# A change to a kernel

A Trainium2 kernel in Tile for eight cores. Each change is traced through the code before it is run; then its result is given, and at the end why.

## The inputs

From the reference program:

~~~python
D_MODEL = 1024
BATCH = 1
SEQ = 1024
DEPTH = 1
N_META = 16
BLOCK_Q = 128
META_PAD = BLOCK_Q - N_META
ATTN_HEADS = 8
HEAD_DIM = 64
ATTN_WIDTH = ATTN_HEADS * HEAD_DIM
CONV_GROUPS = 8
CONV_WIDTH = 512
CONV_K = 3
D_FF = 2816
NORM_EPS = 1e-6
IN_SPLITS = (ATTN_WIDTH, ATTN_WIDTH, ATTN_WIDTH, ATTN_HEADS,
             CONV_WIDTH, CONV_WIDTH, CONV_WIDTH, D_MODEL, D_MODEL)
IN_COLS = ATTN_WIDTH * 3 + ATTN_HEADS + CONV_WIDTH * 3 + D_MODEL * 2
kernel_name = "hybrid_fox_shortconv_macaron_layer"
_drawn_inputs = setup_float32
def setup_float32(seed: int = 0) -> dict:
    key = jax.random.key(0)
    ks = jax.random.split(key, 24)
    nrm = lambda k, shape, scale: jax.random.normal(k, shape, jnp.float32) * scale
    gain = lambda k: 1.0 + 0.05 * jax.random.normal(k, (DEPTH, D_MODEL), jnp.float32)
    return {
        "x": nrm(ks[0], (BATCH, SEQ, D_MODEL), 1.0),
        "meta_tokens": nrm(ks[1], (N_META, D_MODEL), 1.0),
        "w_in": nrm(ks[2], (DEPTH, D_MODEL, IN_COLS), D_MODEL ** -0.5),
        "b_forget": nrm(ks[3], (DEPTH, ATTN_HEADS), 0.1),
        "conv_w": nrm(ks[4], (DEPTH, CONV_K, CONV_WIDTH), CONV_K ** -0.5),
        "w_attn_branch": nrm(ks[5], (DEPTH, ATTN_WIDTH, D_MODEL), ATTN_WIDTH ** -0.5),
        "w_conv_branch": nrm(ks[6], (DEPTH, CONV_WIDTH, D_MODEL), CONV_WIDTH ** -0.5),
        "w_out": nrm(ks[7], (DEPTH, D_MODEL, D_MODEL), D_MODEL ** -0.5),
        "g_ffn1_pre": gain(ks[8]),
        "g_ffn1_post": gain(ks[9]),
        "w_ffn1_in": nrm(ks[10], (DEPTH, D_MODEL, 2 * D_FF), D_MODEL ** -0.5),
        "w_ffn1_out": nrm(ks[11], (DEPTH, D_FF, D_MODEL), D_FF ** -0.5),
        "g_mix_pre": gain(ks[12]),
        "g_mix_post": gain(ks[13]),
        "g_ffn2_pre": gain(ks[14]),
        "g_ffn2_post": gain(ks[15]),
        "w_ffn2_in": nrm(ks[16], (DEPTH, D_MODEL, 2 * D_FF), D_MODEL ** -0.5),
        "w_ffn2_out": nrm(ks[17], (DEPTH, D_FF, D_MODEL), D_FF ** -0.5),
    }
def setup_float32(seed=0):
    import zlib
    import numpy as np
    out = dict(_drawn_inputs(seed))
    spreads = {}
    factors = {'b_forget': 2.966, 'g_ffn2_post': 3.631}
    for name, (base, spread) in spreads.items():
        noise = np.random.default_rng([zlib.crc32(name.encode()), seed]).standard_normal(out[name].shape)
        drawn = base * np.exp(spread * noise) if base else spread * noise
        out[name] = __import__('jax').numpy.asarray(drawn.astype(out[name].dtype))
    for name, factor in factors.items():
        out[name] = (out[name] * factor).astype(out[name].dtype)
    return out
def setup_inputs():
    return {k: jnp.asarray(v).astype(jnp.bfloat16) for k, v in setup_float32(0).items()}
~~~

## The kernel

This version passes the check below. Parts that the changes do not touch are left out, as marked.

~~~python
import numpy as np
import ml_dtypes
import concourse.bass as bass
from concourse import mybir
from concourse.libnrt import PhysicalAddress, get_dma_mask_from_physical, logical_to_physical_core_id
FP = mybir.dt.float32
BF = mybir.dt.bfloat16
I32 = mybir.dt.int32
ACT = mybir.ActivationFunctionType
OP = mybir.AluOpType
AX = mybir.AxisListType
ET = mybir.EngineType
EPS = 1e-6
D = 1024
FH = 1408
NF = 11
T = 272
CHUNKS = ((0, 2), (2, 5), (5, 8), (8, 11))
class Lz:
    def __init__(self, lt, chain, p, idx, lead=()):
        self.lt, self.chain, self.p, self.idx = lt, chain, p, idx
        self.shape = (p[1] - p[0],) + idx.shape
        self.whole = None
    def __getitem__(self, key):
        key = key if isinstance(key, tuple) else (key,)
        a, b, _ = key[0].indices(self.p[1] - self.p[0])
        return Lz(self.lt, self.chain + (("get", key),), (self.p[0] + a, self.p[0] + b), self.idx[key[1:]] if len(key) > 1 else self.idx)
    def rearrange(self, pat, **sizes):
        lhs, rhs = ([[t.split() for t in (s[1:-1] if s[0] == "(" else s,)][0] for s in _terms(side)] for side in pat.split("->"))
        dims = {}
        for names, n in zip(lhs[1:], self.idx.shape):
            known = int(np.prod([sizes[x] for x in names if x in sizes])) if len(names) > 1 else 1
            for x in names:
                dims[x] = n if len(names) == 1 else sizes.get(x, n // known)
        flat = [x for names in lhs[1:] for x in names]
        order = [x for names in rhs[1:] for x in names]
        idx = self.idx.reshape([dims[x] for x in flat]).transpose([flat.index(x) for x in order])
        idx = idx.reshape([int(np.prod([dims[x] for x in names])) for names in rhs[1:]])
        return Lz(self.lt, self.chain + (("rearrange", (pat,), sizes),), self.p, idx)
    def unsqueeze(self, i):
        return Lz(self.lt, self.chain + (("unsqueeze", (i,), {}),), self.p, np.expand_dims(self.idx, i - 1))
    def to_broadcast(self, shape):
        return Lz(self.lt, self.chain + (("to_broadcast", (shape,), {}),), self.p, np.broadcast_to(self.idx, shape[1:]))
    def bitcast(self, dt):
        return Lz(self.lt, self.chain + (("bitcast", (dt,), {}),), self.p, self.idx)
    def real(self):
        ap = self.lt.tile()
        for c in self.chain:
            ap = ap[c[1]] if c[0] == "get" else getattr(ap, c[0])(*c[1], **c[2])
        return ap
    def dyn(self, start, n):
        z = Lz(self.lt, self.chain + (("get", (slice(0, self.shape[0]), bass.ds(start, n))),), self.p, self.idx[:n])
        z.whole = self.idx
        return z
    def region(self):
        m = np.zeros(self.lt.size, bool)
        m[(self.idx if self.whole is None else self.whole).ravel()] = True
        return self.p, m
def _terms(side):
    out, cur = [], None
    for tok in side.replace("(", " ( ").replace(")", " ) ").split():
        if tok == "(":
            cur = []
        elif tok == ")":
            out.append("(" + " ".join(cur) + ")")
            cur = None
        elif cur is not None:
            cur.append(tok)
        else:
            out.append(tok)
    return out
class LT:
    def __init__(self, rec, pool, shape, dt, name, tag, bufs, psum):
        self.rec, self.pool, self.shape, self.dt, self.name, self.tag, self.bufs, self.psum = rec, pool, list(shape), dt, name, tag, bufs, psum
        self.size = int(np.prod(shape[1:]))
        self.ops, self.hist, self.slot, self.ap = set(), [], None, None
        self.prev = rec.lastin.get(tag) if bufs == 1 else None
        if bufs == 1:
            rec.lastin[tag] = self
    def __getitem__(self, key):
        return Lz(self, (), (0, self.shape[0]), np.arange(self.size).reshape(self.shape[1:]))[key]
    def tile(self):
        if self.ap is None:
            tag = self.tag if self.bufs == 1 else f"{self.tag}_{self.slot or 0}"
            self.ap = self.pool.tile(self.shape, self.dt, name=self.name, tag=tag, bufs=1)
        return self.ap
class Clock:
    TICK, PHASE, NEED = 3.413, 1.72, 3060
    def __init__(self):
        self.n = {}
    def rate(self, k):
        hot = lambda i: self.n.get(i, 0.0) >= self.NEED
        return 0.833e-3 if not hot(k - 1) else 0.513e-3 if hot(k - 2) else 0.417e-3
    def run(self, t, cols, wide, extra, commit=True):
        w = wide / max(cols, 1)
# ... lines 96 to 106 left out
class Op:
    def __init__(self, eng, rec):
        self.eng, self.calls, self.deps, self.users, self.tiles = eng, [], set(), [], []
        self.cols, self.wide, self.extra = 0, 0.0, 0.0
        self.dur, self.lat, self.kind, self.table, self.fin = 0.0, 0.12, None, None, None
        self.alts = None
        self.i = len(rec.ops)
        rec.ops.append(self)
    def choose(self, k):
        if self.alts is not None:
            self.eng, self.calls, self.dur, self.lat, self.table = self.alts[k]
def _lz(v):
    return v[:] if isinstance(v, LT) else v
# ... lines 120 to 135 left out
class Rec:
    def __init__(self):
        self.ops, self.cur, self.lastin = [], None, {}
        self.busy_until = 0.0
    def touch(self, op, v, write):
        v = _lz(v)
        if not isinstance(v, Lz):
            return
        lt = v.lt
        p, m = v.region()
        keep = []
        for o, w, q, k in lt.hist:
            hit = o is not op and (w or write) and q[0] < p[1] and p[0] < q[1] and bool((k & m).any())
            if hit:
                op.deps.add(o)
            if not (hit and write and p[0] <= q[0] and q[1] <= p[1] and not (k & ~m).any()):
                keep.append((o, w, q, k))
        keep.append((op, write, p, m))
        lt.hist = keep
        if op not in lt.ops:
            lt.ops.add(op)
            op.tiles.append(lt)
    def op(self, eng, fn, args, kw):
        o = self.cur if self.cur is not None else Op(eng, self)
        args = [_lz(a) for a in args]
        kw = {k: _lz(v) for k, v in kw.items()}
        o.calls.append((fn, args, kw))
        outs = [args[0]] + ([kw["accum_out"]] if "accum_out" in kw else [])
        ins = args[1:] + [v for k, v in kw.items() if k != "accum_out"]
# ... lines 165 to 179 left out
    def flex(self, *ways):
        o = None
        for eng, calls in ways:
            calls = [(fn, [_lz(a) for a in args], {k: _lz(v) for k, v in kw.items()}) for fn, args, kw in calls]
            if o is None:
                o = Op(eng, self)
                o.alts = []
# ... lines 187 to 195 left out
    def emit(self, eng, fn, args, kw):
        res = lambda v: v.real() if isinstance(v, Lz) else v
        return getattr(eng, fn)(*[res(a) for a in args], **{k: res(v) for k, v in kw.items()})
    def custom(self, eng, kind, go, reads, writes, dur, nbytes=0, lag=0.0):
        o = Op(eng, self)
        o.kind, o.go, o.dur, o.nbytes, o.lag = kind, go, dur, nbytes, lag
        for v in reads:
            self.touch(o, v, False)
        for v in writes:
            self.touch(o, v, True)
        return o
    def preset(self, writes, fin):
        o = Op(None, self)
        for v in writes:
            self.touch(o, v, True)
        o.fin = fin
        return o
    def reserve(self, lt):
        if self.cur not in lt.ops:
            lt.ops.add(self.cur)
            self.cur.tiles.append(lt)
    def group(self, eng="PE"):
        return _Group(self, eng)
    def prepare(self):
        ops = self.ops
        for o in ops:
            o.users = []
        for o in ops:
            for d in o.deps:
                d.users.append(o)
        self.tail = [0.0] * len(ops)
        for o in reversed(ops):
            after = {"send": 1.6, "load": 3.0}.get(o.kind, 0.0)
            self.tail[o.i] = o.dur + o.lat + after + max((self.tail[u.i] for u in o.users), default=0.0)
    def plan(self, order=None, start=1.0):
# ... lines 231 to 233 left out
        held, slot_of, slots = set(), {}, {}
        left, undone = [0] * len(ops), {}
        for o in ops:
            if o.fin is not None:
                fin[o.i] = end[o.i] = o.fin
                held.update(o.tiles)
        for o in ops:
            left[o.i] = sum(fin[d.i] is None for d in o.deps)
            for lt in o.tiles:
                undone[lt] = undone.get(lt, 0) + (fin[o.i] is None)
        ready = {e: [] for e in ("PE", "ACT", "DVE", "POOL", "SP")}
        free = {e: start for e in ready}
        dep_t = [0.0] * len(ops)
        clock, dma, table, out = Clock(), max(start, self.busy_until), 3, []
        loads = [o for o in ops if o.kind == "load" and fin[o.i] is None]
        rest, turn = 0, 0.0
        for o in ops:
            if fin[o.i] is None:
                rest += 1
                dep_t[o.i] = max([d.fin for d in o.deps if d.fin is not None], default=0.0)
                if left[o.i] == 0 and o.kind != "load":
                    ready[o.eng].append(o)
        freed = lambda lt: max((end[x.i] for x in lt.ops), default=0.0)
        def slot_time(o):
            t = 0.0
            for lt in o.tiles:
                if lt in held:
                    continue
                if lt.bufs == 1:
                    if lt.prev is not None:
                        if undone.get(lt.prev, 0):
                            return None
                        t = max(t, freed(lt.prev))
                else:
                    ss = slots.setdefault(lt.tag, [None] * lt.bufs)
                    ts = [0.0 if x is None else freed(x) for x in ss if x is None or not undone[x]]
                    if not ts:
                        return None
                    t = max(t, min(ts))
            return t
        while rest:
            best = None
            ready["SP"] = [o for o in loads[:1] if left[o.i] == 0]
            for e, cand in ready.items() if order is None else ():
                c, lim, fe = [], 1e9, free[e]
                for o in cand:
# ... lines 280 to 282 left out
                    ts = slot_time(o)
                    if ts is None:
                        continue
                    t = max(t, ts)
                    if o.kind == "load":
                        t = max(t, dma - PACE)
                    c.append((t, prio[o.i] - (SWITCH if o.table is not None and table not in o.table else 0.0), o))
                    lim = min(lim, t + 0.04)
                if not c:
                    continue
                t, _, o = max((x for x in c if x[0] <= lim), key=lambda x: x[1])
                if best is None or t < best[0]:
                    best = (t, o, e)
            if order is not None:
                o = ops[order[len(out)] % 10000]
                e = o.eng
                ts = slot_time(o)
                assert left[o.i] == 0 and ts is not None
                best = max(free[e], dep_t[o.i], ts, max(dma - PACE, turn) if o.kind == "load" else 0.0), o, e
            assert best is not None, "no op can be issued"
            t, o, e = best
            i = o.i
            took = []
            for lt in o.tiles:
                if lt not in held:
                    held.add(lt)
                    if lt.bufs > 1:
                        ss = slots[lt.tag]
                        k = min((k for k in range(lt.bufs) if ss[k] is None or not undone[ss[k]]),
                                key=lambda k: 0.0 if ss[k] is None else freed(ss[k]))
                        ss[k] = lt
                        took.append((lt, k))
            dur, fill = o.dur, 0
            if o.table is not None and table not in o.table:
                table = min(o.table)
                dur += 1.3
            if e == "PE":
                turn = t
                if 2 < free[e] < t - 0.5:
                    x = free[e]
                    while x < t - 0.25:
                        x = clock.run(x, 128, 128, 0.003)
                        fill += 1
                dur = clock.run(t, o.cols, o.wide, o.extra) - t
            free[e] = t + dur
            end[i] = fin[i] = t + dur + o.lat
            if o.kind == "load":
                b = max(t + 1.7, dma)
                dma = b + o.nbytes / 330e3
                end[i] = fin[i] = dma + 1.0
                loads.pop(0)
            else:
                if o.kind == "send":
                    b = max(t + 0.6, dma - 0.2)
                    end[i] = fin[i] = b + o.nbytes / 330e3 + 0.8 + o.lag
                    free[e] = fin[i] - 0.2 - o.lag
                ready[e].remove(o)
            out.append((t, o, e, took, fill, dur))
            rest -= 1
            for lt in o.tiles:
                undone[lt] -= 1
            for u in o.users:
                if fin[u.i] is None:
                    left[u.i] -= 1
                    dep_t[u.i] = max(dep_t[u.i], fin[i])
                    if left[u.i] == 0 and u.kind != "load":
                        ready[u.eng].append(u)
        return sorted(out, key=lambda x: x[0])
    def issue(self, out, engines, filler):
        done = []
        for t, o, e, took, fill, dur in out:
            for lt, k in took:
                lt.slot = k
            if o.kind == "load":
                o.go(([i for x, i in done if x <= t] or [None])[-1])
            elif o.kind == "send":
                o.go()
            else:
                for _ in range(fill):
                    filler()
                for fn, args, kw in o.calls:
                    inst = self.emit(engines[e], fn, args, kw)
                if e == "PE":
                    done.append((t + dur, inst))
            if LOG is not None:
                LOG.append((t, o.dur, e, o.calls[0][1][0].lt.name if o.calls else o.kind + " " + o.tiles[-1].name))
    def run(self, engines, filler):
        self.prepare()
        for x in SCHEDULE or ():
            self.ops[x % 10000].choose(x // 10000)
        self.issue(self.plan(SCHEDULE), engines, filler)
class _Group:
    def __init__(self, rec, eng):
        self.rec, self.eng = rec, eng
    def __enter__(self):
        self.rec.cur = Op(self.eng, self.rec)
    def __exit__(self, *a):
        self.rec.cur = None
class Eng:
    def __init__(self, rec, name):
        self._rec, self._name = rec, name
    def __getattr__(self, fn):
        return lambda *a, **k: self._rec.op(self._name, fn, a, k)
PACE = 1.6
ORDER = 0.03
SWITCH = 4.0
SCHEDULE = (
    103, 29, 30, 31, 104, 106, 124, 105, 10123, 134, 108, 107, 10143, 32, 125, 126, 10133, 127, 110, 109, 112, 144, 111, 10128,
    135, 136, 145, 113, 114, 115, 137, 121, 146, 116, 117, 122, 147, 118, 120, 129, 131, 119, 10148, 138, 151, 141, 149, 130,
    139, 140, 10132, 10150, 142, 158, 154, 153, 157, 10152, 238, 159, 160, 161, 237, 239, 169, 240, 250, 155, 156, 163, 170, 166,
    165, 167, 168, 249, 253, 254, 255, 256, 265, 266, 177, 267, 268, 162, 164, 257, 258, 259, 260, 261, 171, 172, 182, 173,
    262, 263, 194, 350, 181, 264, 178, 179, 174, 180, 33, 175, 176, 251, 278, 190, 193, 277, 195, 252, 183, 184, 279, 189,
    245, 242, 186, 196, 269, 280, 204, 34, 191, 192, 241, 243, 244, 185, 274, 197, 187, 188, 199, 205, 200, 206, 10207, 198,
    208, 35, 273, 36, 201, 275, 246, 247, 202, 203, 37, 38, 39, 248, 276, 270, 40, 271, 212, 272, 284, 214, 10213, 281,
    282, 283, 209, 10210, 215, 216, 217, 41, 285, 42, 43, 44, 286, 10287, 211, 288, 218, 289, 219, 220, 222, 221, 297, 294,
    224, 290, 223, 298, 295, 225, 45, 46, 47, 48, 226, 227, 228, 229, 291, 10292, 293, 300, 230, 49, 296, 301, 10231, 233,
    10232, 50, 51, 52, 235, 10234, 10236, 359, 53, 54, 302, 376, 351, 381, 543, 299, 303, 304, 321, 323, 322, 305, 306, 360,
    307, 324, 326, 361, 55, 309, 10325, 327, 362, 363, 383, 328, 365, 382, 545, 56, 10378, 539, 329, 364, 57, 58, 10366, 59,
    60, 61, 549, 308, 62, 10352, 330, 310, 331, 544, 546, 311, 541, 385, 332, 312, 550, 333, 334, 313, 542, 10335, 354, 10353,
    63, 357, 10355, 377, 476, 547, 336, 479, 314, 337, 338, 315, 10356, 339, 340, 10358, 10316, 341, 317, 367, 342, 478, 424, 368,
    369, 370, 10344, 347, 379, 371, 319, 349, 372, 540, 373, 477, 320, 318, 425, 374, 10343, 345, 375, 64, 384, 405, 10348, 388,
    481, 65, 407, 386, 10346, 404, 409, 406, 408, 66, 548, 437, 446, 439, 10480, 410, 411, 414, 413, 412, 389, 387, 416, 415,
    417, 418, 419, 420, 390, 392, 438, 445, 380, 421, 67, 10393, 440, 447, 395, 442, 448, 10391, 422, 402, 426, 10394, 423, 450,
    453, 68, 69, 441, 399, 70, 71, 397, 488, 449, 456, 72, 73, 670, 502, 491, 489, 490, 10396, 74, 427, 428, 482, 10398,
    429, 503, 430, 671, 400, 682, 504, 505, 492, 431, 493, 432, 433, 494, 434, 454, 508, 497, 455, 435, 10401, 526, 506, 10458,
    459, 10460, 436, 75, 76, 77, 78, 79, 10403, 461, 507, 515, 10509, 10499, 683, 527, 457, 10510, 485, 511, 451, 10498, 500, 443,
    462, 516, 528, 529, 532, 680, 10483, 465, 10487, 464, 10486, 80, 674, 466, 463, 517, 495, 10484, 595, 10533, 10534, 535, 551, 467,
    471, 468, 10452, 518, 521, 530, 10512, 10444, 651, 10596, 472, 473, 469, 474, 470, 519, 681, 475, 81, 597, 553, 496, 531, 10522,
    520, 82, 501, 10523, 653, 652, 524, 654, 10536, 552, 615, 513, 554, 655, 10525, 10514, 537, 10538, 555, 656, 83, 84, 85, 86,
    658, 616, 657, 617, 618, 619, 87, 557, 621, 622, 661, 88, 659, 664, 634, 89, 636, 10662, 559, 635, 556, 675, 10665, 637,
    558, 638, 620, 628, 625, 10663, 666, 660, 640, 639, 560, 600, 601, 598, 561, 564, 599, 602, 641, 10667, 644, 10626, 623, 10562,
    563, 629, 605, 642, 647, 565, 10627, 566, 630, 603, 608, 604, 643, 648, 624, 10646, 606, 10645, 676, 611, 649, 610, 10609, 10612,
    567, 569, 684, 90, 607, 10631, 570, 10571, 568, 573, 574, 575, 572, 576, 577, 578, 10650, 613, 10614, 678, 632, 685, 10633, 668,
    10669, 672, 679, 673, 688, 686, 677, 91, 92, 690, 580, 579, 582, 687, 581, 93, 689, 583, 584, 585, 586, 94, 95, 96,
    97, 587, 588, 589, 10590, 10691, 695, 10696, 98, 591, 593, 697, 692, 99, 10592, 594, 693, 694, 100, 735, 731, 726, 738, 727,
    739, 101, 102, 701, 734, 747, 746, 751, 743, 730, 698, 750, 10702, 728, 736, 737, 699, 704, 705, 740, 741, 748, 749, 729,
    732, 755, 706, 707, 742, 766, 703, 754, 759, 758, 733, 752, 708, 767, 775, 763, 700, 709, 711, 710, 10712, 753, 713, 762,
    714, 715, 716, 717, 770, 760, 744, 745, 761, 756, 718, 719, 10721, 10720, 724, 757, 776, 764, 765, 10725, 768, 769, 722, 771,
    777, 10723, 778, 796, 772, 789, 780, 792, 781, 779, 843, 782, 783, 788, 845, 10773, 797, 801, 784, 800, 785, 808, 798, 790,
    799, 812, 821, 10844, 791, 774, 840, 841, 842, 846, 809, 802, 847, 803, 813, 793, 820, 805, 848, 849, 850, 851, 794, 852,
    786, 816, 787, 795, 814, 815, 804, 830, 810, 817, 806, 807, 811, 818, 819, 831, 825, 822, 853, 823, 832, 10833, 826, 827,
    834, 835, 836, 837, 857, 10828, 859, 858, 829, 854, 10855, 10838, 856, 860, 824, 839, 861, 10862, 864, 863, 865, 866, 867, 868,
)
LOG = None
def input_shard_spec():
    return {}
def _core_table():
    tab = np.zeros((8, 7, 8), np.float32)
    for r in range(8):
        g, f = r // 2, r % 2
        for rr in range(8):
            if rr % 2 == f:
                gg = rr // 2
                tab[r, 0, rr] = gg < g
                tab[r, 1, rr] = 1.0
                tab[r, 2, rr] = gg > g
                tab[r, 3, rr] = gg == g - 1
                tab[r, 4, rr] = g == 3 and gg == 3
                tab[r, 5, rr] = gg == g + 1
        tab[r, 6, :] = g == 0
    return tab.reshape(8, 56)
def _masks():
    out = np.zeros((4, 128, 4, 128), np.float32)
    q = np.arange(128)
    for m in range(4):
        for j in range(4):
            if j == m:
                out[m, :, j, :] = np.where(q[None, :] <= q[:, None], 0.0, 1e30)
            elif j > m:
                out[m, :, j, :] = 1e30
    return out.reshape(4, 128, 512).astype(ml_dtypes.bfloat16)
def kernel(tc, ins, outs):
    nc = tc.nc
    out_d = outs[0]
    sp = nc.sync
    rec = Rec()
    pe, act, dve, pool = (Eng(rec, n) for n in ("PE", "ACT", "DVE", "POOL"))
    with (
        tc.sbuf_pool(name="sb", bufs=1) as sb,
        tc.psum_pool(name="ps", bufs=1) as ps,
    ):
        def st(shape, dt, name, tag=None, bufs=1):
            return LT(rec, sb, shape, dt, name, tag or name, bufs, False)
        def now(lt):
            lt.tile()
            return lt
        def pmm(name, shape=(128, 512), dt=FP):
            return LT(rec, ps, shape, dt, name, "b", 7, True)
        top = LT(rec, ps, (128, 512), FP, "top", "t", 1, True)
        pid = sp.partition_id()
        g = sp.snap(pid // 2)
        f = sp.snap(pid % 2)
        fv = nc.vector.snap(nc.vector.partition_id() % 2)
        ident_d = nc.inline_tensor(np.eye(128, dtype=np.float32).astype(ml_dtypes.bfloat16), name="c_ident")
        tri_d = nc.inline_tensor(np.triu(np.ones((128, 128), np.float32)), name="c_tri")
        tab_d = nc.inline_tensor(_core_table(), name="c_tab")
# ... lines 479 to 481 left out
        sp.dma_start(out=xt[0].tile()[:], in_=x_d[bass.ds(g * 128, 128), :])
        sp.dma_start(out=xt[2].tile()[:], in_=ins["meta_tokens"][:, :])
        ident = st([128, 128], BF, "ident")
        nc.scalar.dma_start(out=ident.tile()[:], in_=ident_d[:, :])
        vecs1 = st([8, 128], BF, "vecs1")
        nc.scalar.dma_start(out=vecs1.tile()[:], in_=ins["g_ffn1_pre"][0].rearrange("(k p) -> k p", p=128))
        nc.scalar.preload_act_table(ACT.Sqrt)
        sp.dma_start(out=xt[1].tile()[:], in_=x_d[bass.ds(896 - g * 128, 128), :])
# ... lines 490 to 495 left out
        def dma(dst, src, nbytes):
            if early[0]:
                sp.dma_start(out=dst.real(), in_=src)
                rec.busy_until += nbytes / 330e3
                rec.preset([dst], rec.busy_until + 0.9)
                return
            def go(gate):
                ins_ = sp.dma_start(out=dst.real(), in_=src)
                if gate is not None:
                    tc.add_manual_dep(ins_.ins, gate.ins.name,
                                      mybir.DependencyInfo(mybir.DependencyClass.Sync, mybir.DependencyReason.DATA))
            rec.custom("SP", "load", go, [], [dst], 0.62, nbytes)
        def piece(key, shape, tag, src, part=None):
            def go():
                if key not in W:
                    W[key] = st(shape, BF, "_".join(str(i) for i in key) if isinstance(key, tuple) else key, tag)
                t = W[key][:] if part is None else W[key][:, part]
                n = t.shape[1] if len(t.shape) == 3 else 1
                step = n if early[0] else max(1, n * 1024 // max(1024, int(np.prod(t.shape[1:]))))
                for lo in range(0, n, step):
                    k = slice(lo, min(lo + step, n)) if n > 1 else slice(None)
                    dma(t[:, k], src if early[0] else src[:, k], 256 * int(np.prod(t[:, k].shape[1:])))
            pend.setdefault(key, []).append(go)
        def load(*keys):
            for k in keys:
                for go in pend.pop(k):
                    go()
# ... lines 523 to 528 left out
        KCH = {1: CHUNKS, 2: [(i, min(i + 2, NF)) for i in range(0, NF, 2)]}
        KTAG = {1: [f"wout{c}" for c in range(4)], 2: ["wk", "wv", "wq", "wcc", "wci", "wcb"]}
# ... lines 531 to 534 left out
        def wout(n, k):
            c = [i for i, (lo, hi) in enumerate(KCH[n]) if lo <= k < hi][0]
            return W[f"w{n}out", c][:, k - KCH[n][c][0], :]
        WM = ((0, 4), (4, 8), (8, 11))
# ... lines 539 to 550 left out
        piece("maskB", [128, 512], "maskB", mflat[bass.ds(384 - g * 128, 128), :])
        for name, key, tag in (("wba", "w_attn_branch", "wout0"), ("wbc", "w_conv_branch", "wout1")):
            for i, row in ((0, f * 256), (1, 256 - f * 256)):
                piece(name, [128, 4, 512], tag,
                      ins[key][0][bass.ds(row, 256), bass.ds(f * 512, 512)].rearrange("(k p) c -> p k c", p=128), slice(2 * i, 2 * i + 2))
        for i in range(2):
            piece(("wo", i), [128, 2, D], f"wout{2 + i}",
# ... lines 558 to 562 left out
        def load_small():
            for i, n in enumerate(("g_mix_pre", "g_ffn2_pre")):
                dma(vecs[8 * i:8 * i + 8, :], ins[n][0].rearrange("(k p) -> k p", p=128), 4096)
            for j in range(3):
                dma(vecs[16 + 2 * j:18 + 2 * j, :],
                    ins["conv_w"][0, j, bass.ds(f * 256, 256)].rearrange("(k p) -> k p", p=128), 4096)
            load("wf")
            dma(bfb[:], ins["b_forget"][0:1, bass.ds(f * 4, 4)].to_broadcast([128, 4]), 4096)
            dma(tab[:], tab_d[bass.ds(pid, 1), :].to_broadcast([128, 56]), 32768)
            dma(tri[:], tri_d[:, :], 65536)
            rec.busy_until += 2.3
# ... lines 574 to 589 left out
        OFF, NT = (0, 144, 128), (128, 128, 16)
        CS = (slice(0, 128), slice(128, 272))
        LO = (0, 16)
        xn = st([128, 8, T], BF, "xn")
        KT = st([67, 8, 4, 128], BF, "KT")
        KM = st([67, 4, 16], BF, "KM")
        VT = st([128, 8, 256], BF, "VT")
        VM = st([16, 256], BF, "VM")
# ... lines 598 to 607 left out
        with (
            tc.collective(replica_groups=[list(range(8))], shared_outs=[t.tile()[:] for t in shared], sems=32) as cc,
            tc.manual_schedule(engines={ET.PE, ET.Activation, ET.DVE, ET.Pool, ET.SP}),
        ):
            sems = iter(cc.sems)
            def pair_send(dst, src):
                sem = next(sems)
                def go():
                    d, s = _lz(dst).real(), _lz(src).real()
                    for arm in tc.SwitchCoreId([ET.Pool], n=128):
                        ph = arm.pa.phys
                        to = PhysicalAddress.from_phys(ph ^ 1)
                        cc.remote_dma(d, s, remote_sem=sem, pid=to.pnc, routing_id=to.rid,
                                      dma_engine_mask=get_dma_mask_from_physical(ph, ph ^ 1))
                    cc.wait_inc(sem, 16, acquire=[d])
                rec.custom("POOL", "send", go, [src], [dst], 0.3, 100e3)
            def bcast(dst, src):
                sem = next(sems)
                def go():
                    d = _lz(dst).real()
                    inc = cc.remote_dma_broadcast_einops(d, _lz(src).real(), remote_sem=sem, repeat="R p f -> S p R f")
                    cc.wait_inc(sem, inc, acquire=[d])
                rec.custom("POOL", "send", go, [src], [dst], 0.3, 100e3, 1.0)
            def mates(arm):
                r = arm.logical % 8
                base = arm.logical - r
                return r, [logical_to_physical_core_id(base + i, arm.node_id_4, trn_type="TRN2") for i in range(8)]
            def quad_masks(ph, targets):
                taken, res = 0, [0] * len(targets)
                for i in sorted(range(len(targets)), key=lambda i: bin(get_dma_mask_from_physical(ph, targets[i])).count("1")):
                    free = get_dma_mask_from_physical(ph, targets[i]) & ~taken
                    mine = [e for e in range(16) if free >> e & 1][:4]
                    assert len(mine) == 4
                    res[i] = sum(1 << e for e in mine)
                    taken |= res[i]
                return res
            def quad_send(parts, acquire, reads):
                sem = next(sems)
                def go():
                    for arm in tc.SwitchCoreId([ET.Pool], n=512):
                        r, phys = mates(arm)
                        targets = [phys[2 * i + r % 2] for i in range(4)]
                        trs = []
                        for tp, mask in zip(targets, quad_masks(arm.pa.phys, targets)):
                            to = PhysicalAddress.from_phys(tp)
                            pcs = [([s.real()], [bass.Dst(d.real(), rid=to.rid, pnc=to.pnc, write_sem=sem.sem)])
                                   for d, s in parts(r // 2)]
                            trs.append(bass.RemoteDMATransfer(dma_engine_mask=mask, pieces=pcs))
                        cc.remote_dma_fused(trs)
                    cc.wait_inc(sem, 16, acquire=[a.real() for a in acquire])
                rec.custom("POOL", "send", go, reads, acquire, 0.4, 400e3, 2.3)
            def run(gen):
                for _ in gen:
                    pass
            def copy(dst, src):
                rec.flex(("DVE", [("tensor_copy", [dst, src], {})]), ("ACT", [("copy", [dst, src], {})]))
            def scaled(dst, src, by):
                rec.flex(("DVE", [("tensor_scalar", [dst, src, by, None, OP.mult], {})]), ("ACT", [("mul", [dst, src, by], {})]))
            def dve_pool(fn, *args):
                rec.flex(("DVE", [(fn, list(args), {})]), ("POOL", [(fn, list(args), {})]))
            def bc(v, n):
                return v.unsqueeze(2).to_broadcast([128, v.shape[1], n])
            def kappa(mul):
                return 2 / (0.703952253 ** 3 * mul)
            def rstd(ss, n, mul, name, eng=dve):
                v, a, r = (st([128, 1], FP, f"{i}{name}", f"nw{i}", 4)[0:n, :] for i in "var")
                eng.tensor_scalar(v, ss[0:n, 0:1], EPS * kappa(mul) ** 2, ss[0:n, ss.shape[1] - 1:ss.shape[1]], OP.add, OP.add)
                eng.tensor_scalar(r.bitcast(I32), v.bitcast(I32), -0.5, float(0x5F1FFFF9), OP.mult, OP.add)
                eng.tensor_scalar(a, r, r, v, OP.mult, OP.mult)
                eng.tensor_scalar(r, a, -2.38924456, r, OP.add, OP.mult)
                eng.tensor_scalar(a, r, r, v, OP.mult, OP.mult)
                eng.tensor_scalar(r, a, -3 / 0.703952253 ** 2, r, OP.add, OP.mult)
                return r
            HALF = (slice(0, 512), slice(512, 1024))
            def sums(name):
                return st([128, 3 if name == "f21" else 2], FP, f"ss{name}", "ss", 6)
            def sumsq(ss, src, n, c, k, name):
                jk = st([128, 512], BF, f"jk{name}{c}", "jk", 2)[:, 0:src.shape[1]]
                a = ss[0:n, c:c + 1]
                rec.flex(("ACT", [("activation", [jk[0:n, :], src, ACT.Square], dict(scale=k / 32.0, accum_out=a))]),
                         ("DVE", [("scalar_tensor_tensor", [jk[0:n, :], src, k ** 2 / D, src, OP.mult, OP.mult], dict(accum_out=a))]))
            def rstd_act(ss, n, mul, name):
                v, a, r = (st([128, 1], FP, f"{i}{name}", f"nw{i}", 4)[0:n, :] for i in "var")
                dve.tensor_scalar(v, ss[0:n, 0:1], EPS / mul ** 2, ss[0:n, ss.shape[1] - 1:ss.shape[1]], OP.add, OP.add)
                act.activation(a, v, ACT.Sqrt)
                dve.reciprocal(r, a)
                return r
            def to_feat(xs, n, s, c, gain, tp):
                k = slice(4 * c, 4 * c + 4)
                with rec.group():
                    for kk in range(4 * c, 4 * c + 4):
                        pe.transpose(tp[:, kk - 4 * c, 0:n], xs[0:n, kk * 128:(kk + 1) * 128], ident[0:n, 0:n])
                evict_feat(tp, n, s, c, gain)
            def evict_feat(tp, n, s, c, gain):
                k, cols = slice(4 * c, 4 * c + 4), slice(OFF[s], OFF[s] + n)
                rec.flex(("DVE", [("tensor_tensor", [xn[:, k, cols], tp[:, :, 0:n], bc(gain[:, k], n), OP.mult], {})]),
                         ("ACT", [("mul", [xn[:, kk, cols], tp[:, kk - 4 * c, 0:n], gain[:, kk:kk + 1]], {}) for kk in range(4 * c, 4 * c + 4)]))
            def feat_tiles(name):
                return [pmm(f"tp{name}{c}", (128, 4, 128), BF) for c in range(2)]
# ... lines 707 to 720 left out
            def grouped(n, size=8):
                for lo in range(0, n, size):
                    with rec.group():
                        yield from range(lo, min(lo + size, n))
# ... lines 725 to 763 left out
            def pieces(ph, s):
                cut = (0, 512, 768, 1024) if (ph, s) == ("f2", 1) else (0, 512, 1024)
                return [slice(a, b) for a, b in zip(cut, cut[1:])]
            def proj_out(ph, s, c, nk, x, w, scale):
                o = own[s, c] = st([128, 512], BF, f"own{ph}{s}{c}", f"own{s}{c}")
                for i, col in enumerate(pieces(ph, s)):
                    if col.start // 512 != c:
                        continue
                    to = slice(col.start - 512 * c, col.stop - 512 * c)
                    po = pmm(f"po{ph}{s}{i}")
                    for k in grouped(nk, 4):
                        mm(po[:, 0:to.stop - to.start], x(k), w(k)[:, col], start=k == 0, stop=k == nk - 1)
                    scaled(o[:, to], po[:, 0:to.stop - to.start], scale)
                    pair_send(rv[ph, s, c][:, to], o[:, to])
            def ffn_out(ph, n_, s, c):
                proj_out(ph, s, c, NF, lambda k: hid[s][:, k, (lo := LO[s] if ph == "f1" else 0):lo + 128], lambda k: wout(n_, k), 1.0)
            def post(ph, s, n, src, dst, mul, add, nxt):
                y = st([128, D], BF, f"y{ph}{s}", "P", 2)
# ... lines 782 to 792 left out
                yield
                if nxt is None:
                    dve.scalar_tensor_tensor(dst[:], yg[:].dyn(fv * 512, 512), r, src[:].dyn(fv * 512, 512), OP.mult, OP.add)
                    return
# ... lines 797 to 802 left out
            def pair_add(ph, s):
                def add(y, col):
                    c = col.start // 512
                    to = slice(col.start - 512 * c, col.stop - 512 * c)
                    dve.tensor_tensor(y[:, col], own[s, c][:, to], rv[ph, s, c][:, to], OP.add)
                return add
            def chain_to(ph, s, src, dst, mul, gain):
                ss = sums(f"{ph}{s}n")
                yield from post(ph, s, 128, src, dst, mul, pair_add(ph, s), ss)
                yield from pre_norm(dst, s, ss, gain, f"{ph}{s}n")
            def meta_chain(gain):
                v = rvm[:].rearrange("p (g f) c -> p f g c", f=2)
                def add(y, col):
                    gs = slice(col.start // 256, col.stop // 256)
                    dve.tensor_tensor(y[0:16, col].rearrange("p (g c) -> p g c", g=2), v[:, 0, gs], v[:, 1, gs], OP.add)
                hm = st([16, D], BF, "hm", "mx1")
                ss = sums("mn")
                yield from post("f1", 2, 16, xt[2], hm, 0.5, add, ss)
                yield from pre_norm(hm, 2, ss, gain, "mn")
# ... lines 822 to 854 left out
            def wsum(src, row, n, name):
                tmp = st([128, n, 8], FP, f"wt{name}", "wt", 2)
                dst = st([128, n], FP, f"ws{name}", "ws", 4)
                dve_pool('tensor_tensor', tmp[:], src, tab[:, 8 * row:8 * row + 8].unsqueeze(1).to_broadcast([128, n, 8]), OP.mult)
                dve.tensor_reduce(dst[:], tmp[:], AX.X, OP.add)
                return dst
            def forget(s):
# ... lines 862 to 886 left out
                G = st([128, 8], FP, f"G{s}", "G")
                aug = st([128, 8, 3], BF, f"aug{s}", "aug")
                g1 = st([128, 8], FP, f"g1{s}", "g1")
                def split(i, n):
                    q = slice(4 * i, 4 * i + 4)
                    dve.tensor_copy(aug[0:n, q, 0], G[0:n, q])
                    dve.tensor_tensor(g1[0:n, q], G[0:n, q], aug[0:n, q, 0], OP.subtract)
                    dve.tensor_copy(aug[0:n, q, 1], g1[0:n, q])
                    dve.tensor_tensor(aug[0:n, q, 2], g1[0:n, q], aug[0:n, q, 1], OP.subtract)
                def place(i, n, dst):
                    ap_ = pmm(f"augp{s}{i}")
                    for hh in grouped(4):
                        mm(ap_[64:67, n * hh:n * hh + n], aug[0:n, 4 * i + hh, :], ident[0:n, 0:n], start=True, stop=True)
                    dve.tensor_copy(dst[64:67, :, :], ap_[64:67, 0:4 * n].rearrange("p (h n) -> p h n", h=4))
# ... lines 901 to 915 left out
                place(0, 128, Ks[s])
                blk = (lambda gg: gg) if s == 0 else (lambda gg: 7 - gg)
                quad_send(lambda gg: [(KT[:, blk(gg)], Ks[s][:]), (VT[:, blk(gg), :], Vs[s][:])],
                          [KT[:, 0:4], VT[:, 0:4]] if s == 0 else [KT[:, 4:8], VT[:, 4:8]], [Ks[s], Vs[s]])
            def proj(name, w, m, cs):
                p = pmm(name)
                n = cs.stop - cs.start
                for k in grouped(8):
                    mm(p[:, 0:n], w[:, k, m * 128:(m + 1) * 128], xn[:, k, cs], start=k == 0, stop=k == 7)
                return p
            def k_unit(s, m):
                kp = proj(f"kp{s}{m}", W["wk"], m, CS[s])
                for hh in range(2):
                    copy(Ks[s][0:64, 2 * m + hh, :], kp[64 * hh:64 * hh + 64, LO[s]:LO[s] + 128])
                    if s:
                        copy(KM[0:64, 2 * m + hh, :], kp[64 * hh:64 * hh + 64, 0:16])
            def v_unit(t):
                vp = pmm(f"vp{t}")
                n = NT[t]
                for k in grouped(8):
                    mm(vp[0:n, 0:256], xn[:, k, OFF[t]:OFF[t] + n], W["wv"][:, k, :], start=k == 0, stop=k == 7)
                copy((Vs + [VM])[t][:], vp[0:n, 0:256])
            def q_unit(s, m):
                qp = proj(f"qp{s}{m}", W["wq"], m, slice(OFF[s], OFF[s] + 128))
                for hh in range(2):
                    scaled(Qt[s][0:64, 2 * m + hh, :], qp[64 * hh:64 * hh + 64, 0:128], -0.125)
# ... lines 942 to 954 left out
            def gate_unit(s, i, m):
                gp = proj(f"gp{i}{m}{s}", (W["wga"], W["wgc"])[i], m, slice(OFF[s], OFF[s] + 128))
                act.activation(tg[i][:, s, m, :], gp[:, 0:128], ACT.Tanh, scale=0.5)
# ... lines 958 to 994 left out
            def meta_scores(b):
                mp = pmm(f"mp{b}")
                for hh in grouped(4):
                    mm(mp[:, 16 * hh:16 * hh + 16], Qt[b][:, hh, :], KM[:, hh, :], start=True, stop=True)
                ms[b] = st([128, 4, 16], FP, f"ms{b}")
                copy(ms[b][:], mp[:, 0:64].rearrange("p (u k) -> p u k", u=4))
                m0[b] = st([128, 4], FP, f"m0{b}")
                dve.tensor_reduce(m0[b][:], ms[b][:], AX.X, OP.min)
                lsum[b] = st([128, 4, 3], FP, f"lsum{b}")
                oz[b] = st([128, 2, 128], BF, f"oz{b}")
            def att_s(b, hh):
                nb = 4 + 4 * b
                u = f"{b}{hh}"
                S = [pmm(f"S{u}{q}") for q in range(1 + b)]
# ... lines 1009 to 1028 left out
            def att_n(b, hh):
                p, ri = P[b, hh]
                ls = lsum[b][:, hh, :]
                if b:
                    dve.tensor_scalar(ri[:], ls[:, 0:1], ls[:, 1:2], ls[:, 2:3], OP.add, OP.add)
                else:
                    dve.tensor_tensor(ri[:], ls[:, 0:1], ls[:, 1:2], OP.add)
                dve.reciprocal(ri[:], ri[:])
# ... lines 1037 to 1082 left out
            def w_out(b):
                for c in range(2):
                    proj_out("mx", b, c, 4, lambda k: mxt[b][:, k * 128:(k + 1) * 128], lambda k: W["wo", k // 2][:, k % 2, :], 0.5)
            for b in range(2):
                meta_scores(b)
# ... lines 1088 to 1105 left out
            def send_out(b):
# ... lines 1107 to 1109 left out
                def go():
                    for arm in tc.SwitchCoreId([ET.Pool, ET.SP], n=512):
# ... lines 1112 to 1115 left out
                        cc.remote_dma(outbuf.tile()[:, blk, half], o.tile()[:], remote_sem=sem, pid=to.pnc, routing_id=to.rid,
                                      dma_engine_mask=get_dma_mask_from_physical(arm.pa.phys, phys[0]))
                        if r == 0:
                            n = sum(bin(get_dma_mask_from_physical(p, phys[0])).count("1") for p in phys)
                            cc.wait_inc(sem, n, acquire=[outbuf.tile()[:, 4 * b:4 * b + 4, :]])
                            sp.dma_start(out=out_d[0][512 * b:512 * b + 512, :].rearrange("(b p) c -> p b c", p=128),
                                         in_=outbuf.tile()[:, 4 * b:4 * b + 4, :])
# ... lines 1123 to 1125 left out
            rec.run({"PE": nc.tensor, "ACT": nc.scalar, "DVE": nc.vector, "POOL": nc.gpsimd},
                    lambda: nc.tensor.matmul(top.tile()[:, 256:384], ident.tile()[:], ident.tile()[:], start=True, stop=True))
~~~

## The check

Each version is built for the chip and then run in the instruction-level simulator with its race detector on. The run must end, and the outputs must be finite and agree with the reference within bounds. A version can fail by a data race, a semaphore race, a deadlock, NaN or inf, wrong values, a read of memory that it has not written, or a refusal by the build. The simulator fills memory that was never written with NaN and refuses most reads of bytes that still belong to an earlier tile. Tile gives a tile its slot at its first write; tiles of one tag take their slots in the order in which the code first writes them, while other ready work may be reordered; a deadlock over slots is found when the kernel is built.

## Change 1, to the kernel above

~~~diff
--- before.py
+++ after.py
@@ -347,7 +347,7 @@
                     dep_t[u.i] = max(dep_t[u.i], fin[i])
                     if left[u.i] == 0 and u.kind != "load":
                         ready[u.eng].append(u)
-        return sorted(out, key=lambda x: x[0])
+        return out if order is not None else sorted(out, key=lambda x: x[0])
     def issue(self, out, engines, filler):
         done = []
         for t, o, e, took, fill, dur in out:
@@ -387,41 +387,41 @@
 ORDER = 0.03
 SWITCH = 4.0
 SCHEDULE = (
-    103, 29, 30, 31, 104, 106, 124, 105, 10123, 134, 108, 107, 10143, 32, 125, 126, 10133, 127, 110, 109, 112, 144, 111, 10128,
-    135, 136, 145, 113, 114, 115, 137, 121, 146, 116, 117, 122, 147, 118, 120, 129, 131, 119, 10148, 138, 151, 141, 149, 130,
-    139, 140, 10132, 10150, 142, 158, 154, 153, 157, 10152, 238, 159, 160, 161, 237, 239, 169, 240, 250, 155, 156, 163, 170, 166,
-    165, 167, 168, 249, 253, 254, 255, 256, 265, 266, 177, 267, 268, 162, 164, 257, 258, 259, 260, 261, 171, 172, 182, 173,
-    262, 263, 194, 350, 181, 264, 178, 179, 174, 180, 33, 175, 176, 251, 278, 190, 193, 277, 195, 252, 183, 184, 279, 189,
-    245, 242, 186, 196, 269, 280, 204, 34, 191, 192, 241, 243, 244, 185, 274, 197, 187, 188, 199, 205, 200, 206, 10207, 198,
-    208, 35, 273, 36, 201, 275, 246, 247, 202, 203, 37, 38, 39, 248, 276, 270, 40, 271, 212, 272, 284, 214, 10213, 281,
-    282, 283, 209, 10210, 215, 216, 217, 41, 285, 42, 43, 44, 286, 10287, 211, 288, 218, 289, 219, 220, 222, 221, 297, 294,
-    224, 290, 223, 298, 295, 225, 45, 46, 47, 48, 226, 227, 228, 229, 291, 10292, 293, 300, 230, 49, 296, 301, 10231, 233,
-    10232, 50, 51, 52, 235, 10234, 10236, 359, 53, 54, 302, 376, 351, 381, 543, 299, 303, 304, 321, 323, 322, 305, 306, 360,
-    307, 324, 326, 361, 55, 309, 10325, 327, 362, 363, 383, 328, 365, 382, 545, 56, 10378, 539, 329, 364, 57, 58, 10366, 59,
-    60, 61, 549, 308, 62, 10352, 330, 310, 331, 544, 546, 311, 541, 385, 332, 312, 550, 333, 334, 313, 542, 10335, 354, 10353,
-    63, 357, 10355, 377, 476, 547, 336, 479, 314, 337, 338, 315, 10356, 339, 340, 10358, 10316, 341, 317, 367, 342, 478, 424, 368,
-    369, 370, 10344, 347, 379, 371, 319, 349, 372, 540, 373, 477, 320, 318, 425, 374, 10343, 345, 375, 64, 384, 405, 10348, 388,
-    481, 65, 407, 386, 10346, 404, 409, 406, 408, 66, 548, 437, 446, 439, 10480, 410, 411, 414, 413, 412, 389, 387, 416, 415,
-    417, 418, 419, 420, 390, 392, 438, 445, 380, 421, 67, 10393, 440, 447, 395, 442, 448, 10391, 422, 402, 426, 10394, 423, 450,
-    453, 68, 69, 441, 399, 70, 71, 397, 488, 449, 456, 72, 73, 670, 502, 491, 489, 490, 10396, 74, 427, 428, 482, 10398,
-    429, 503, 430, 671, 400, 682, 504, 505, 492, 431, 493, 432, 433, 494, 434, 454, 508, 497, 455, 435, 10401, 526, 506, 10458,
-    459, 10460, 436, 75, 76, 77, 78, 79, 10403, 461, 507, 515, 10509, 10499, 683, 527, 457, 10510, 485, 511, 451, 10498, 500, 443,
-    462, 516, 528, 529, 532, 680, 10483, 465, 10487, 464, 10486, 80, 674, 466, 463, 517, 495, 10484, 595, 10533, 10534, 535, 551, 467,
-    471, 468, 10452, 518, 521, 530, 10512, 10444, 651, 10596, 472, 473, 469, 474, 470, 519, 681, 475, 81, 597, 553, 496, 531, 10522,
-    520, 82, 501, 10523, 653, 652, 524, 654, 10536, 552, 615, 513, 554, 655, 10525, 10514, 537, 10538, 555, 656, 83, 84, 85, 86,
-    658, 616, 657, 617, 618, 619, 87, 557, 621, 622, 661, 88, 659, 664, 634, 89, 636, 10662, 559, 635, 556, 675, 10665, 637,
-    558, 638, 620, 628, 625, 10663, 666, 660, 640, 639, 560, 600, 601, 598, 561, 564, 599, 602, 641, 10667, 644, 10626, 623, 10562,
-    563, 629, 605, 642, 647, 565, 10627, 566, 630, 603, 608, 604, 643, 648, 624, 10646, 606, 10645, 676, 611, 649, 610, 10609, 10612,
-    567, 569, 684, 90, 607, 10631, 570, 10571, 568, 573, 574, 575, 572, 576, 577, 578, 10650, 613, 10614, 678, 632, 685, 10633, 668,
-    10669, 672, 679, 673, 688, 686, 677, 91, 92, 690, 580, 579, 582, 687, 581, 93, 689, 583, 584, 585, 586, 94, 95, 96,
-    97, 587, 588, 589, 10590, 10691, 695, 10696, 98, 591, 593, 697, 692, 99, 10592, 594, 693, 694, 100, 735, 731, 726, 738, 727,
-    739, 101, 102, 701, 734, 747, 746, 751, 743, 730, 698, 750, 10702, 728, 736, 737, 699, 704, 705, 740, 741, 748, 749, 729,
-    732, 755, 706, 707, 742, 766, 703, 754, 759, 758, 733, 752, 708, 767, 775, 763, 700, 709, 711, 710, 10712, 753, 713, 762,
-    714, 715, 716, 717, 770, 760, 744, 745, 761, 756, 718, 719, 10721, 10720, 724, 757, 776, 764, 765, 10725, 768, 769, 722, 771,
-    777, 10723, 778, 796, 772, 789, 780, 792, 781, 779, 843, 782, 783, 788, 845, 10773, 797, 801, 784, 800, 785, 808, 798, 790,
-    799, 812, 821, 10844, 791, 774, 840, 841, 842, 846, 809, 802, 847, 803, 813, 793, 820, 805, 848, 849, 850, 851, 794, 852,
-    786, 816, 787, 795, 814, 815, 804, 830, 810, 817, 806, 807, 811, 818, 819, 831, 825, 822, 853, 823, 832, 10833, 826, 827,
-    834, 835, 836, 837, 857, 10828, 859, 858, 829, 854, 10855, 10838, 856, 860, 824, 839, 861, 10862, 864, 863, 865, 866, 867, 868,
+    29, 30, 31, 104, 106, 10124, 123, 125, 126, 105, 108, 107, 110, 133, 109, 10134, 111, 127, 128, 144, 135, 112, 121, 113,
+    114, 115, 131, 136, 129, 116, 10143, 137, 118, 117, 120, 10138, 139, 145, 146, 147, 10148, 151, 350, 122, 141, 149, 130, 152,
+    142, 150, 119, 10132, 157, 158, 153, 154, 10140, 238, 159, 160, 237, 239, 169, 171, 165, 240, 166, 170, 245, 254, 155, 257,
+    172, 161, 163, 250, 162, 156, 164, 178, 249, 174, 167, 168, 258, 246, 247, 193, 177, 251, 252, 259, 260, 248, 253, 255,
+    241, 256, 185, 187, 195, 194, 196, 242, 173, 175, 182, 176, 32, 186, 243, 270, 244, 278, 269, 277, 279, 280, 190, 33,
+    181, 188, 189, 179, 180, 266, 265, 199, 197, 34, 271, 272, 204, 273, 183, 184, 191, 267, 268, 192, 205, 200, 206, 10207,
+    208, 35, 36, 274, 201, 202, 203, 37, 261, 262, 38, 284, 212, 275, 263, 213, 39, 40, 276, 198, 264, 281, 282, 283,
+    41, 42, 285, 286, 43, 44, 214, 45, 10287, 209, 10210, 215, 216, 217, 218, 288, 289, 290, 46, 211, 291, 219, 220, 222,
+    224, 221, 294, 223, 297, 298, 295, 10292, 293, 47, 48, 49, 225, 226, 227, 228, 229, 230, 10231, 233, 50, 51, 10232, 10234,
+    52, 300, 235, 10236, 543, 301, 302, 296, 359, 53, 349, 303, 54, 55, 321, 304, 305, 299, 545, 376, 539, 354, 381, 322,
+    306, 324, 326, 308, 307, 325, 103, 544, 56, 57, 360, 323, 546, 327, 328, 329, 330, 331, 332, 351, 309, 383, 540, 361,
+    362, 10356, 310, 333, 357, 335, 334, 378, 363, 365, 58, 476, 59, 336, 311, 10355, 10358, 10385, 60, 364, 549, 384, 10382, 312,
+    10478, 313, 541, 337, 314, 61, 62, 338, 315, 339, 340, 341, 342, 10316, 63, 319, 317, 477, 343, 345, 10344, 386, 347, 318,
+    348, 10353, 377, 10366, 10320, 405, 10346, 404, 367, 368, 407, 369, 406, 409, 424, 408, 10352, 479, 550, 411, 370, 410, 371, 414,
+    437, 412, 413, 372, 415, 417, 373, 416, 480, 481, 445, 374, 375, 64, 65, 66, 418, 419, 420, 395, 542, 421, 387, 439,
+    379, 438, 440, 380, 427, 425, 428, 426, 429, 422, 390, 10394, 10447, 441, 446, 448, 430, 431, 451, 449, 482, 10397, 450, 442,
+    399, 453, 10460, 423, 10396, 67, 393, 68, 402, 10458, 398, 484, 432, 433, 69, 70, 10392, 71, 452, 488, 10483, 434, 10489, 485,
+    403, 72, 491, 490, 10487, 502, 400, 435, 10486, 492, 388, 10391, 493, 503, 461, 494, 401, 459, 10454, 505, 436, 456, 495, 504,
+    73, 74, 75, 76, 77, 455, 497, 10498, 10389, 526, 462, 508, 496, 595, 515, 457, 10499, 443, 500, 547, 464, 10510, 466, 463,
+    465, 10509, 506, 78, 467, 527, 528, 529, 471, 532, 516, 468, 517, 472, 518, 511, 615, 469, 10534, 10444, 473, 470, 474, 475,
+    10501, 521, 10533, 530, 523, 10522, 551, 79, 596, 507, 10512, 519, 531, 552, 80, 535, 651, 524, 10536, 520, 513, 10525, 10514, 597,
+    652, 653, 537, 548, 10538, 555, 654, 617, 81, 655, 82, 553, 83, 84, 618, 657, 616, 554, 557, 656, 658, 619, 664, 559,
+    620, 622, 556, 621, 558, 560, 661, 85, 10662, 625, 636, 637, 628, 634, 627, 635, 638, 10665, 10663, 10626, 564, 598, 10629, 599,
+    10565, 659, 600, 639, 601, 660, 566, 561, 640, 602, 10562, 641, 623, 624, 563, 86, 603, 630, 678, 87, 604, 647, 605, 644,
+    676, 570, 571, 631, 88, 642, 672, 567, 674, 89, 90, 91, 92, 643, 93, 677, 611, 606, 568, 666, 569, 684, 10648, 572,
+    573, 574, 575, 576, 10645, 607, 10646, 10667, 94, 608, 10612, 10609, 649, 675, 10650, 577, 578, 10610, 579, 581, 580, 10582, 583, 670,
+    584, 585, 586, 587, 613, 679, 668, 10614, 632, 10669, 673, 10633, 686, 588, 589, 682, 683, 95, 96, 10590, 688, 685, 680, 97,
+    98, 593, 681, 591, 10592, 687, 99, 100, 594, 690, 101, 102, 671, 734, 726, 730, 738, 747, 689, 10691, 695, 740, 10696, 746,
+    748, 749, 697, 692, 731, 727, 701, 728, 751, 735, 763, 739, 10693, 694, 750, 729, 741, 767, 758, 755, 766, 762, 732, 736,
+    733, 703, 737, 698, 699, 10702, 704, 705, 706, 742, 754, 752, 753, 743, 700, 756, 707, 708, 709, 710, 712, 711, 757, 10713,
+    714, 744, 745, 764, 760, 765, 770, 715, 716, 717, 718, 719, 10721, 759, 775, 771, 776, 768, 724, 720, 769, 761, 722, 777,
+    772, 725, 10723, 800, 797, 780, 796, 782, 778, 779, 773, 843, 785, 801, 804, 774, 845, 798, 784, 799, 840, 781, 805, 808,
+    788, 789, 792, 844, 802, 803, 841, 783, 793, 809, 817, 786, 846, 787, 816, 812, 813, 842, 847, 848, 849, 850, 794, 790,
+    851, 852, 791, 795, 830, 820, 810, 811, 806, 807, 814, 831, 815, 821, 825, 818, 853, 819, 822, 823, 832, 826, 10833, 827,
+    834, 824, 857, 10858, 859, 10828, 829, 854, 10855, 860, 856, 835, 836, 837, 10838, 839, 861, 10862, 864, 863, 865, 866, 867, 868,
 )
 LOG = None
 def input_shard_spec():
~~~

### Trace

1. Hunks, in the diff's order.
- `plan` now ends with `return out if order is not None else sorted(...)`. With a `SCHEDULE` present, `issue` emits in table order instead of order of modelled time. This touches tile slots, since `lt.slot = k` and most `tile()` calls happen in `issue`.
- `SCHEDULE` is replaced. This alters the emission order on PE, ACT, DVE and POOL, the place of SP's loads among it, the way chosen for each `flex` op (value // 10000), the slots of the seven `b` banks and of the rotating tags (among them `nw`, `ss`, `jk`, `P`, `wt`, `ws`), the load gates and the filler counts. No shape, semaphore count or operand changes.

2. Is the new table a permutation of the ops that need issuing? `while rest` runs once per op without a preset time, and reads `order[len(out)] % 10000`. A duplicate of an op other than a load would raise at `ready[e].remove(o)`; a missing op would leave its users at `left != 0`, or the table short.
- First stretch: 104 to 152 were ticked off. 104, 106, 10124, 123, 125, 126, 105, 108, 107, 110, 133, 109, 10134, 111, 127, 128, 144, 135, 112, 121 and so on, with 10132 and 10140 later; all 49 appear once.
- 103 led the old table and now stands after 325.
- Last stretch: 840 to 868 are each present, for example 843, 845, 840, 844, 841, 846, 842, 847 to 852, then 830, 820, and the tail 861, 10862, 864, 863, 865 to 868.
- Loads: 29, 30, 31, then 32 after 176, 33 after 190, up to 101, 102; they ascend as before.
No gap or repeat turned up in these stretches; the middle was not ticked in full.

3. Can the new order place a reader before its writer? `touch` adds a dependence for every overlapping pair where one side writes. In table mode `assert left[o.i] == 0 and ts is not None` runs before each op is taken, and `left[u.i] -= 1` happens only when a producer is taken. Hence in `out`, untouched by a sort, every op stands after all its dependences. A bad table would stop as a build refusal rather than a race. The question is therefore whether the assert holds.
- Op 103 moved far back: its body lies in left-out lines, so its users cannot be listed.
- A visible shape at the end: 843 and 845 precede 844 and 846, then 847, 848, 849, 850, 851, 852 in rising order, then 853. This fits a six-step `rstd` (846 to 851) and the final operation (852), with 853 the send. In the new table 846 precedes 842, while the old one had 842 first; nothing printed ties 842 to 846.
- A middle shape: 572, then 573 to 576, then 577, 578 run in rising order.
No inversion could be established.

4. Does dropping the sort break slot order? Consider a `b` tile. `slot_time` returns None unless some slot has `ss[x]` with `not undone[x]`, meaning every op of the earlier tile has already been taken. In `out` those ops then precede the new first op. `issue` sets `lt.slot = k` for that op and only then emits it, so `tile()` asks for tag `b_k` after all uses of the preceding tile on that tag.
For a `bufs=1` tag, `undone.get(lt.prev, 0)` must be zero, giving the same order along `lt.prev`. First trip: the slots are None and k is 0. Later trips pick the slot with the smallest `freed` value among finished ones, a slot that is still None counting as 0.0. That value is only a forecast; choosing differently changes waiting time, not ownership. Later writes follow the emitted earlier accesses, from which Tile generates the waits. This closes on `if x is None or not undone[x]`.

5. Could the modelled times mislead the load gates? For a load, `go` gets the last PE instruction in `done` with `x <= t`. `done` now holds only PE instructions emitted earlier in table order. The first loads 29, 30, 31 find `done` empty, so the gate is None and no manual dependence is added. A middle load such as 64, after 375, gets an instruction already emitted, and so does the last, 102. Could SP wait for a PE instruction that in turn waits for that load? A gate precedes the load in emission, and a consumer of the load follows it by step 3, so the edge points backwards. `if gate is not None` handles the early case.

6. Can Pool block forever in `cc.wait_inc`? Every core builds one table, and each `go` issues its remote transfer before its wait. Suppose the earliest unfinished operation in this common order is a send. Its source comes from earlier finished operations on every core, so each partner can reach the same send, post its write, and satisfy the 16 or `inc`. Each send takes its own `next(sems)` when recorded, before scheduling, so reordering sends cannot make two share a semaphore. The body of `send_out` is partly left out; its printed wait applies only for `r == 0`, after the `remote_dma` that all arms issue. No circular wait follows.

7. Could a faster partner overwrite a receive buffer early? The destinations are `rv[...]`, `KT` and `VT`; allocation of `rv` is in left-out lines, so reuse between phases cannot be stated. Local reads of received data do follow `wait_inc(..., acquire=[d])` through the recorded write of `d`. The table is common to all cores, and nothing printed shows a new early remote write.

8. Are newly chosen `flex` ways legal? The tags changed on, for example, 124, 134, 138, 140, 382, 385 and 693, while 152 returned to its first way. The printed ways are `copy`, `scaled`, `sumsq` and `evict_feat` between DVE and ACT, and `dve_pool` between DVE and POOL.
The Trainium skill's PSUM page allows ScalarE and VectorE to read PSUM and denies GpSimd. The first four never choose POOL. In `wsum`, `tmp` and `tab` come from `st`, hence SBUF; `src` is supplied in left-out lines, so its memory cannot be certified there. `sumsq` scales by `k/32` before squaring on ACT and by `k**2/1024` on DVE: the same value.

9. Do the altered filler counts damage an accumulation? Fillers write `top[:, 256:384]` with `start=True`. By the same PSUM page such a matmul clears has-written bits across its bank. `top` has its own tag `t`, and the `b` tiles lie in other banks; two live tiles do not share a bank. A sum split by `grouped(nk, 4)` therefore keeps its bits when fillers fall between its groups. Other uses of `top` are unprinted. Matmuls finish in program order on PE, which holds for split sums provided their groups stay in order, and step 3's assert enforces that, since each group writes the same region.

10. Weighing: the sort only rearranged an already valid sequence, and emitting the table itself keeps every dependence and slot release backwards. The riskiest new access is the first write into a recycled `b` bank at table position, closed by the `undone` test and the assert. The remaining risk is a build-time assertion from an unticked table entry or an unprinted operand of a `flex` choice. The forecast is that the version builds and agrees with the reference.

Verdict before the run: it passes the check (chance of passing: 89 in 100).

### Result

The version passed the check.

## Why change 1 passed

A near version deadlocked:

~~~text
concourse.bass_interp.DeadlockException: Deadlock detected!
Tile PT11_3621 (needed by I-3622, InstTensorCopy from kernel.py::198) is waiting for a slot of tag 'PT_0' of pool 'sb' (bufs=1); all of that tag's slots are held by PT13_3604.
Tile pomx00_3641 (needed by I-3642, InstMatmult from kernel.py::198) is waiting for a slot of tag 'b_0' of pool 'ps' (bufs=1); all of that tag's slots are held by ptp110_3598.
If the tiles on a line above must be live at the same time, raise bufs= for their tag or give some of them another tag.
Core 0, ins I-3628, InstTensorCopy from kernel.py::198 deadlocked waiting for instruction I-3622, InstTensorCopy from kernel.py::198 to complete in instruction I-3628
[cut]
~~~

From that version to this one:

~~~diff
--- before.py
+++ after.py
@@ -348,5 +348,5 @@
                     if left[u.i] == 0 and u.kind != "load":
                         ready[u.eng].append(u)
-        return sorted(out, key=lambda x: x[0])
+        return out if order is not None else sorted(out, key=lambda x: x[0])
     def issue(self, out, engines, filler):
         done = []
~~~

The place most likely to break is a tile's first emission. `plan` hands out a slot when the table takes the tile's first op (`took.append((lt, k))`), and only that op's `t` carries the slot's release time. For a later op on the same tile, `slot_time` does `if lt in held: continue`. An op with no dependence on the first, for example one filling another region from another engine, can therefore get a smaller `t`.

Sorting by `t` can put that op before the slot's release, and before `lt.slot = k`. `tile()` then uses `self.slot or 0`, so the tile falls to slot 0. `return out if order is not None` keeps table order: the slot is set first, and `if x is None or not undone[x]` has every op of the earlier tile already emitted.

The near version has the same table and still sorts. Its message names `PT_0` and `b_0`. PT11's copy waits for PT13, while pomx00's matmul waits for ptp110. Likely PT13's reader stands behind that matmul on PE and the waiting copy reads ptp110, which closes the ring. Which op was moved ahead is not printed, since `att_t` is left out. The rule comes from the code and the two slot waits from the message; the links that close them into a ring are inferred.

On a chip. No chip run of this version is shown, and a pass in the simulator leaves that open.

The trace in hindsight. The forecast was right. Steps 3 and 4 decided it: with the table's order kept, the assert and the `undone` test put every dependence and slot release earlier in emission. Step 10 is false in "The sort only rearranged an already valid sequence": sorting can move an op ahead of the one that sets `lt.slot`, and the near version deadlocked with exactly that sort. The trace thus judged the new order sound without seeing why the old return was unsafe for this table. The pass settles the unticked table entries of steps 2 and 3, and the build's acceptance of the `flex` choices in step 8. Steps 7 and 8 rested in part on left-out lines (`rv`, the `src` of `wsum`), as they said. Step 6 is wrong to treat `cc.wait_inc` as a place where Pool can block: by default it only declares the coming count and holds no engine, and this core's later accesses of the buffers in `acquire` wait for it. Step 7's list of remote destinations is incomplete, since the printed `send_out` also writes `outbuf`.

To carry over. When a planner assigns slots in one order and emits in another, check whether a second, independent op of a tile can be emitted before the op that carries the slot assignment, and what slot the fallback then gives it.
